# A change to a kernel

A Trainium2 kernel in raw Bass. Each change is traced through the code before it is run; then its result is given, and at the end why.

## The inputs

From the reference program:

~~~python
D_MODEL = 1024
BATCH = 1
SEQ = 512
DEPTH = 1
DEC_BATCH = 8
DEC_SEQ = 16
PAST_LEN = 512
CHUNK = 64
N_MEM = 256
EPS = 1e-6
GDN_HEADS = 4
GDN_DK = 128
GDN_DV = 128
GDN_CONV = 4
GDN_QK = GDN_HEADS * GDN_DK
GDN_V = GDN_HEADS * GDN_DV
GDN_CONV_DIM = 2 * GDN_QK + GDN_V
SC_DIM = 256
SC_GROUPS = 4
SC_CONV = 3
SB_HEADS = 4
SB_DH = 64
SB_W = SB_HEADS * SB_DH
SB_BLOCK = 128
D_MIX = GDN_V + SC_DIM + SB_W
IN_SIZES = (GDN_QK, GDN_QK, GDN_V, GDN_V, GDN_HEADS, GDN_HEADS,
            SC_DIM, SC_DIM, SC_DIM, SB_W, SB_W, SB_W)
D_IN = 2 * GDN_QK + 2 * GDN_V + 2 * GDN_HEADS + 3 * SC_DIM + 3 * SB_W
MEM_HEADS = 4
MEM_DH = 128
MEM_W = MEM_HEADS * MEM_DH
D_FF = 2816
FFN_CONV = 3
kernel_name = "hybrid_streaming_encoder_step"
F32 = jnp.float32
~~~

The reference program's inputs, by name, type and shape:

~~~text
x_prompt: float32 [1, 512, 1024]
x_sample: float32 [8, 16, 1024]
mem_prompt: float32 [1, 256, 1024]
state_gdn: float32 [1, 8, 4, 128, 128]
cache_gdn_conv: float32 [1, 8, 3, 1536]
cache_sc_conv: float32 [1, 8, 2, 256]
cache_sb_k: float32 [1, 8, 512, 4, 64]
cache_sb_v: float32 [1, 8, 512, 4, 64]
cache_mem_k: float32 [1, 8, 256, 4, 128]
cache_mem_v: float32 [1, 8, 256, 4, 128]
cache_ffn_conv: float32 [1, 8, 2, 2816]
norm_mix_g: float32 [1, 1024]
w_in: float32 [1, 1024, 3592]
gdn_conv_w: float32 [1, 4, 1536]
gdn_A_log: float32 [1, 4]
gdn_dt_bias: float32 [1, 4]
gdn_norm_g: float32 [1, 128]
sc_conv_w: float32 [1, 3, 256]
sc_norm_g: float32 [1, 256]
sb_norm_g: float32 [1, 256]
w_mix_out: float32 [1, 1024, 1024]
norm_mem_g: float32 [1, 1024]
mem_in_norm_g: float32 [1, 1024]
w_mq: float32 [1, 1024, 512]
w_mk: float32 [1, 1024, 512]
w_mv: float32 [1, 1024, 512]
mq_norm_g: float32 [1, 128]
mk_norm_g: float32 [1, 128]
w_mo: float32 [1, 512, 1024]
norm_ffn_g: float32 [1, 1024]
w_gate: float32 [1, 1024, 2816]
w_up: float32 [1, 1024, 2816]
ffn_conv_w: float32 [1, 3, 2816]
w_down: float32 [1, 2816, 1024]
~~~

## The kernel

This version passes the check below. Parts that the changes do not touch are left out, as marked.

~~~python
import concourse.bass as bass
from concourse import mybir
from contextlib import ExitStack
import math
F32 = mybir.dt.float32
F32R = mybir.dt.float32r
ALU = mybir.AluOpType
ACT = mybir.ActivationFunctionType
AX = mybir.AxisListType
P = 128
D_MODEL, SEQ, DEC_BATCH, DEC_SEQ, PAST_LEN = 1024, 512, 8, 16, 512
KD = D_MODEL // P
TOK = SEQ + DEC_BATCH * DEC_SEQ
PT = SEQ // P
NT = TOK // P
HALF = TOK // 2
N_MEM, EPS = 256, 1e-6
HEADS, DK = 4, 128
GDN_DIM = 3 * HEADS * DK
SC_DIM, SB_W, SB_DH = 256, 256, 64
D_IN = 3592
D_FF = 2816
FT = D_FF // P
GAB = 2048
SCOL = GAB + 2 * HEADS
CKCOL = SCOL + 3 * SC_DIM + SB_W
PAD = 3
RMAX = 60.0
RING = 6
BLK = 2048
LEVELS = 7
BLOCK = 64
LM_RING = 12
X_PARTS = 4
SAMPLE_LEVELS = 4
LANE_SIZES = (("w8", 64), ("cacheT", 288), ("cacheS", 32), ("gmk", 128), ("gcw", 48), ("scw", 6), ("gout", 8), ("gmq", 1),
              ("dtb", 4), ("alog", 4))
LANE_AT = {}
LANES = 0
for _name, _n in LANE_SIZES:
    LANE_AT[_name] = (LANES, _n)
    LANES += _n
SCRATCH = 1024
EARLY = 1152
ARENA = 16512
R0 = ARENA
R1 = R0 + NT * D_MODEL * 4
R2 = R1 + 2 * KD * TOK * 4
RF = R2 + 5 * BLK * 4
R3 = R2 + 6 * BLK * 4
CQ = R3 + 16 * TOK * 4
KT = CQ + 2 * TOK * 4
YB = KT + 2 * TOK * 4
TILE = 2048
DEEP = 4
# ... lines 56 to 62 stand in the diff
    ctx = ExitStack()
    with ctx:
        at_r5 = [R5]
        def at(name, shape, offset, dt=F32):
            return nc.alloc_sbuf_tensor_at(name, shape, dt, offset=offset)
        def keep(name, shape, dt=F32):
            n = 4
            for s in shape[1:]:
                n *= s
            t = at(name, shape, at_r5[0], dt)
            at_r5[0] += (n + 31) // 32 * 32
            return t
        def sem(name):
            return ctx.enter_context(nc.semaphore(name))
        def spread(ap, axis, shape):
            return ap.unsqueeze(axis).to_broadcast(shape)
        xres = at("xres", [P, NT, D_MODEL], R0)
        mhi = at("mhi", [P, KD, N_MEM], EARLY, F32R)
        memT = at("memT", [P, KD, N_MEM], RF)
        mlo = at("mlo", [P, KD, N_MEM], RF, F32R)
        scr = [at(f"scr{n}", [P, HEADS, P], R0 + 2048 * n) for n in range(10)]
        att_a = [at(f"att_a{n}", [P, 640], R0 + 5152 * n) for n in range(DEEP)]
        att_m = [at(f"att_m{n}", [P, 648], R0 + 5152 * n + 2560 if n < 3 else MEMV) for n in range(DEEP)]
        att_t = [t[:, 0:640] for t in att_m]
        hhi = at("hhi", [P, KD, TOK], R1, F32R)
        hlo = at("hlo", [P, KD, TOK], R1 + KD * TOK * 4, F32R)
        junk_mk = at("junk_mk", [P, HEADS, P], R3)
        SLOT = (EARLY, EARLY + 4096, EARLY + 8192, MEMV - 4096, RF, RF + 4096,
                R3 + 12 * TOK * 4, R3 + 12 * TOK * 4 + 4096)
        kTs = [at(f"kTs{n}", [P, 2, 512], SLOT[(0, 1, 4, 5)[n % 4]]) for n in range(DEC_BATCH)]
        vraw = [at(f"vraw{n}", [P, 4, 256], SLOT[(2, 3, 6, 7)[n % 4]]) for n in range(DEC_BATCH)]
        qbl = at("qbl", [P, 2, DEC_BATCH, 32], EARLY + 12288)
        ovs = [at(f"ovs{n}", [P, P], EARLY + 14336 + 512 * n) for n in range(2)]
        XT = [at(f"XT{n}", [P, HEADS, P], EARLY + TILE * n) for n in range(NT)]
        qkD = [at(f"qkD{n}", [P, HEADS, P], EARLY + TILE * (NT + n) if n < 2 else RF + TILE * (n - 2)) for n in range(NT)]
        LT = [at(f"LT{n}", [P, HEADS, P], R5 + TILE * n) for n in range(NT)]
        BT = TILE // 2
        XTb = [at(f"XTb{n}", [P, HEADS, BLOCK], R0 + TILE * (1, 1, 3, 3, 5)[n] + BT * (n % 2)) for n in range(NT)]
        Xb = [at(f"Xb{n}", [P, HEADS, BLOCK], MEMV - 4096 + BT * n if n < PT else R0 + TILE * 5 + BT) for n in range(NT)]
        lmb = [at(f"lmb{n}", [P, HEADS, BLOCK], MEMV + BT * n if n < PT else CQ + BT * (n - PT)) for n in range(LM_RING)]
        stS = at("stS", [P, DEC_BATCH, HEADS, P], R1 + 20480)
        stP = [at(f"stP{n}", [P, HEADS, P], R1 + 20480 + 16384 + 2048 * n) for n in range(2)]
        mkraw = [at(f"mkraw{n}", [P, 2, 512], R1 + 12288 + 4096 * n if n < 7 else EARLY) for n in range(DEC_BATCH)]
        kmT = [at(f"kmT{n}", [P, HEADS, N_MEM], EARLY + 4096 * n if n < 3 else R5 + 3328 + 4096 * (n - 3) if n < 5
                  else R1 + 4096 * (n - 5)) for n in range(DEC_BATCH)]
        vmask = [at(f"vmask{n}", [P, DEC_BATCH, P], R5 + 4096 * n) for n in range(2)]
        apart_q, apart_w = [at("apart_q", [P, 2, HEADS, P], R1), at("apart_w", [P, 2, HEADS, P], R1 + 2 * TILE)]
        smp_vn, smp_o = [at(f"smp{n}", [P, HEADS, P], R1 + TILE * (4 + n)) for n in range(2)]
        rsrc = [at(f"rsrc{n}", [P, HEADS, P], CQ + TILE * n) for n in range(2)]
        sqG = [at(f"sqG{n}", [P, TOK], CQ + TOK * 4 * n) for n in range(2)]
        rG = [at(f"rG{n}", [P, TOK], KT + TOK * 4 * n) for n in range(2)]
        mxhi = at("mxhi", [P, KD, TOK], R3 + 4 * TOK * 4, F32R)
        mxlo = at("mxlo", [P, KD, TOK], R1, F32R)
        sqA = [at(f"sqA{n}", [P, TOK], EARLY + 2560 * n if n < 4 else RF + 2560 * (n - 4) if n < 7 else SLOT[3]) for n in range(8)]
        sumrow = at("sumrow", [P, TOK], EARLY + 4 * 2560)
        qdiag = [at(f"qdiag{n}", [P, HEADS, P], EARLY + TILE * n) for n in range(2)]
        gT = at("gT", [P, TOK], YB)
        sqM = [at(f"sqM{n}", [P, TOK], R3 + 30720 + 2560 * n) for n in range(HEADS)]
        qrow = at("qrow", [P, TOK], R3 + 30720 + 2560 * HEADS)
        wraw = [at(f"wraw{n}", [P, BLK], R2 + BLK * 4 * n) for n in range(3)]
        wlo = [at(f"wlo{n}", [P, BLK], R2 + BLK * 4 * n, F32R) for n in range(3)]
        whi_gate = at("whi_gate", [P, BLK], EARLY + 4096, F32R)
        whi = [at(f"whi{n}", [P, BLK], R2 + BLK * 4 * (3 + n), F32R) for n in range(2)]
        qkvz = at("qkvz", [P, 16, TOK], R3)
        cq = at("cq", [P, 2, TOK], CQ)
        cq_odd = [at(f"cq_odd{n}", [P, SEQ], o) for n, o in enumerate((R0 + 18016, R3 + 38912))]
        yb = at("yb", [P, 2, TOK], YB)
        kT = at("kT", [P, 2, TOK], KT)
        xT = at("xT", [P, KD, TOK], R3)
        sqx = [at(f"sqx{n}", [P, 2, TOK], EARLY + 5120 * n) for n in range(3)]
        xhi = at("xhi", [P, KD, TOK], R0, F32R)
        xlo = at("xlo", [P, KD, TOK], R3 + KD * TOK * 4, F32R)
        SQX = (0, 1, 2, 1)
        mrow = [at(f"mrow{n}", [P, D_MODEL], CQ + 4096 * n) for n in range(2)]
        rx = at("rx", [P, TOK], YB)
        rcol = at("rcol", [P, NT], YB + TOK * 4)
        qm = at("qm", [P, HEADS, TOK], R3)
        omhi = at("omhi", [P, HEADS, TOK], R3 + 10240, F32R)
        omlo = at("omlo", [P, HEADS, TOK], R3 + 20480, F32R)
        gmem = at("gmem", [P, D_MODEL], R3 + 30720)
# ... lines 143 to 182 left out
        T_AT = {"gate": (R0, R0 + 6144), "up": (RF, at_ones)}
# ... lines 184 to 234 left out
        s = {n: sem(n) for n in (
# ... lines 236 to 244 left out
            "quarters", "s_raw", "s_hi", "s_lo", *[f"t{n}_{k}" for n in ("raw", "hi", "lo") for k in ("gate", "up")],
# ... lines 246 to 309 left out
        def gu_block(kind, j):
            return B_GU[j][1 if kind == "up" else 0]
        def seventh(kind, j):
            return j - SEVEN[kind][0] + 1
# ... lines 314 to 334 left out
        SEVEN_BLOCKS = {gu_block(kind, j): (kind, j) for kind in SEVEN for j in SEVEN[kind]}
# ... lines 336 to 362 left out
        def _(pe):
# ... lines 364 to 1073 left out
            across_half(("gate", 0), B_GU[0][0], 0)
            turn_norm3(4)
            across_half(("up", 0), B_GU[0][1], 0)
# ... lines 1077 to 1079 left out
            across_half(("gate", 0), B_GU[0][0], 1)
            across_half(("up", 0), B_GU[0][1], 1)
            def seven(kind, j):
# ... lines 1083 to 1100 left out
                first = kind == "gate" and seventh(kind, j) == 1
# ... lines 1102 to 1113 left out
                use[name, 1, 1] = use[name, 1, 0] if kind == "up" else use[name, "p5"]
                ends[i] = ("bank", (name, 1, 0))
            for j in range(1, FT // 2):
                for kind in ("gate", "up"):
                    if j in SEVEN[kind]:
# ... lines 1119 to 1259 left out
        def _(pool):
# ... lines 1261 to 1324 left out
            for l in range(LEVELS):
                up = lmask[:, l + 1, :] if l < LEVELS - 1 else uptri[:, :]
                link(G.tensor_tensor(lmask[:, l, :], up, lmask[:, l, :], ALU.subtract))
# ... lines 1328 to 1332 left out
                link(G.tensor_tensor(newi[:, 0:16], newi[:, 0:16], newi[:, 16 * q:16 * q + 16], ALU.add))
            link(G.tensor_copy(newm[0:64, 96:112], newi[0:64, 0:16]))
            link(G.tensor_copy(newm[64:P, 112:128], newi[64:P, 0:16]))
            G.tensor_scalar(newi[:, :], newm[:, :], -1.0, 1.0, ALU.mult, ALU.add).then_inc(s["consts"], 1)
            past = [n for n in range(NI) if not is_sample(n)]
            for n in past:
                evacuated(pool, ("z", n, 0))
                for t, v in ((att_a, 0.0), (att_m, 1.0)):
                    own = t[n % DEEP][:, 512:640]
                    ins = sel(out=own, in_=own, compare_op=ALU.is_ge, fill=v, base=-1, pattern=[[-1, P]], channel_multiplier=1)
                ins.then_inc(s["past_ready"], 1)
            def decays(i):
                pool.wait_ge(s["dt_ready"], i + 1)
                if i >= 2:
                    pool.wait_ge(s["lt_ready"], i - 1)
                G.tensor_tensor(scr[8 + i % 2][:, :, :], scr[4 + i % 2][:, :, :],
                                spread(tri(i)[:, :], 1, [P, HEADS, P]), ALU.mult).then_inc(s["dtu_ready"], 1)
            def level_mask(n):
                l, i = LM_ORDER[n]
                if n >= LM_RING:
                    filled(pool, ("Y",) + LM_ORDER[n - LM_RING])
                G.tensor_tensor(lmb[n % LM_RING][:, :, :], LTb[i][:, :, :], spread(lmask[:, l, upper], 1, [P, HEADS, BLOCK]),
                                ALU.mult).then_inc(s["lm_ready"], 1)
            filled(pool, ("z", NI - 1, 0))
            decays(0)
            for i in range(NT):
                if i + 1 < NT:
                    decays(i + 1)
                else:
                    filled(pool, ("grow", PT))
                    for n in range(PT, PT + 2):
                        level_mask(n)
                pool.wait_ge(s["lb_ready"], i + 1)
                link(G.tensor_tensor(XTb[i][:, :, :], LTb[i][:, :, :], spread(lmask[:, 0, upper], 1, [P, HEADS, BLOCK]), ALU.mult))
                G.tensor_tensor(XTb[i][:, :, :], spread(bident[:, :], 1, [P, HEADS, BLOCK]), XTb[i][:, :, :], ALU.subtract)\
                    .then_inc(s["xt0_ready"], 1)
                if i < PT:
                    level_mask(i)
            for n in range(PT + 2, len(LM_ORDER)):
                level_mask(n)
                if n == 15:
                    for j in range(NT):
                        ins = G.memset(XT[j][:, :, :], 0.0)
                    ins.then_inc(s["xt_zero"], 1)
            passed(pool, B_SB)
            G.memset(apart_w[:, :, :, :], 0.0)
            G.memset(apart_q[:, :, :, :], 0.0).then_inc(s["apart_zero"], 1)
            for i in B_OUT[0]:
                cut_lo(i)
            evacuated(pool, ("vn", PT))
            for h in range(HEADS):
                if h >= 2:
                    filled(pool, ("dSs", h - 2, 1))
                G.tensor_tensor(vmask[h % 2][:, :, :], spread(smp_vn[:, h, :], 1, [P, DEC_BATCH, P]),
                                spread(own8[:, :], 2, [P, DEC_BATCH, P]), ALU.mult).then_inc(s["vm_ready"], 1)
            for n, f in enumerate(GN):
                if n == 0:
                    filled(pool, ("oT", 0))
                pool.wait_ge(s["yhi_ready"], n + 1)
                G.tensor_tensor(mxlo[:, f, :], mixed(f), mxhi[:, f, :].bitcast(F32), ALU.subtract)\
                    .then_inc(s["ylo_ready"], 1)
            passed(pool, B_MV[1])
            for n in range(2):
                ins = G.memset(pz[n][:, :, :, :], 0.0)
            ins.then_inc(s["pz_ready"], 1)
            for n in range(3):
                for g in range(2):
                    evacuated(pool, ("norm3", n, g))
            for k in range(2):
                G.tensor_tensor(xq[0, k][:, :, :], quarter(hhi, 0, k).bitcast(F32), quarter(hlo, 0, k).bitcast(F32), ALU.add)\
                    .then_inc(s["quarters"], 1)
            def weight_sums(kind, j):
                i, t = gu_block(kind, j), traw[kind]
                pool.wait_ge(w_loaded[i % 3], 16 * (i // 3 + 1))
                passed(pool, gu_block(kind, j - 1))
                w = wv(wraw, i)
                G.tensor_tensor(t[:, 0], corner(w, 0, 1), corner(w, 0, 0), ALU.subtract)
                G.tensor_tensor(corner(w, 0, 1), corner(w, 1, 1), corner(w, 0, 1), ALU.subtract).then_inc(s["traw_" + kind], 1)
                pool.wait_ge(s["traw_" + kind], 2 * seventh(kind, j) - 1)
                link(G.tensor_tensor(t[:, 1], corner(w, 1, 1), t[:, 0], ALU.subtract))
                G.tensor_tensor(t[:, 2], corner(w, 1, 0), t[:, 1], ALU.subtract).then_inc(s["traw_" + kind], 1)
            pool.wait_ge(s["s_raw"], 4)
            weight_sums("up", 1)
            for j in SEVEN["gate"]:
                weight_sums("up", j)
        @block.scalar
        def _(act_e):
            V = nc.scalar.activation
            e = act_e
            chain = [0]
            def link(ins):
                chain[0] += 1
                ins.then_inc(s["act_chain"], 1)
                e.wait_ge(s["act_chain"], chain[0])
            def cut_hi(i):
                e.wait_ge(w_loaded[i % 3], 16 * (i // 3 + 1))
                if i == B_GU[0][0]:
                    filled(e, ("ms", PT, 1))
                elif i >= 2:
                    passed(e, i - 2)
                kind, j = SEVEN_BLOCKS.get(i, (None, 0))
                if kind:
                    e.wait_ge(s["traw_" + kind], 2 * seventh(kind, j) - 1)
                V(wv(whi, i), wv(wraw, i), ACT.Copy).then_inc(s["w_hi_ready"], 1)
                if kind:
                    e.wait_ge(s["traw_" + kind], 2 * seventh(kind, j))
                    V(thi[kind][:, :, :, :], traw[kind][:, :, :, :], ACT.Copy).then_inc(s["thi_" + kind], 1)
            def rstd(col, n=1, width=D_MODEL, sem="rstd_ready"):
                link(V(stat[:, 1, col:col + n], stat[:, 0, col:col + n], ACT.Ln, bias=epsc[:, :], scale=1.0 / width))
                V(stat[:, 2, col:col + n], stat[:, 1, col:col + n], ACT.Exp, scale=-0.5).then_inc(s[sem], 1)
            def hi_part(kind, n, dst):
                for g in range(2):
                    b = filled(e, (kind, n, g))
                    V(dst[:, :, half64(g)], eighths(b), ACT.Copy).then_inc(s["h_hi_ready"], 1)
            LN_EXP = "natural_log_exp_and_others"
            e.preload_act_table_set(LN_EXP)
            e.wait_ge(s["eps_ready"], 1)
            e.wait_ge(s["gains_loaded"], 16)
            def token_hi(p):
                e.wait_ge(s[f"x_loaded{p}"], 16)
                for k in (2 * p, 2 * p + 1):
                    V(xhi[:, k, :], xT[:, k, :], ACT.Copy, scale=gains[:, 0, k:k + 1]).then_inc(s["xhi_ready"], 1)
            def token_square(p):
                if p == 3:
                    e.wait_ge(s["sqs_ready"], 2)
                V(sqx[SQX[p]][:, :, :], xT[:, 2 * p:2 * p + 2, :], ACT.Square).then_inc(s["sqx_ready"], 1)
            token_hi(0)
            e.wait_ge(w_loaded[0], 16)
            V(whi[0][:, BLK // 2:BLK], wraw[0][:, BLK // 2:BLK], ACT.Copy).then_inc(s["w_hi_ready"], 1)
            token_square(0)
            token_hi(1)
            token_square(1)
            token_hi(2)
            token_hi(3)
            cut_hi(1)
            token_square(2)
            token_square(3)
            cut_hi(B_CQ)
            for h in range(2):
                b = filled(e, ("rx", h))
                ins = V(rx[:, h * HALF:(h + 1) * HALF], bank[b][:, 0:HALF], ACT.Ln, bias=epsc[:, :], scale=1.0 / D_MODEL)
                ins.then_inc(bank_free[b], 1)
            evacuated(e, ("rx", 1))
            V(rx[:, :], rx[:, :], ACT.Exp, scale=-0.5).then_inc(s["rx_ready"], 1)
            for k in range(KD):
                e.wait_ge(s["hf_ready"], k + 1)
                V(hhi[:, k, :], xT[:, k, :], ACT.Copy).then_inc(s["hhi_ready"], 1)
            b = filled(e, ("rcol", 0))
            V(rcol[:, :], bank[b][:, 0:8 * NT].rearrange("p (t e) -> p t e", e=8)[:, :, 0], ACT.Copy).then_inc(bank_free[b], 1)
            evacuated(e, ("rcol", 0))
            for t in range(NT):
                b = filled(e, ("ck", 0, t))
                V(ckv[:, t, :], bank[b][:, :], ACT.Copy, scale=rcol[:, t:t + 1]).then_inc(bank_free[b], 1)
            e.wait_ge(s["small_loaded"], 16)
            e.wait_ge(s["mrow_loaded"], 32)
            for n in range(2):
                ins = V(mrow[n][:, :], mrow[n][:, :], ACT.Square, accum_out=stat[:, 0, n:n + 1])
            link(ins)
            rstd(0, 2, sem="mk_rstd")
            def gate(ct):
                e.wait_ge(s["conv_done"], ct + 3)
                V(cb[ct % 2][:, PAD:PAD + TOK], qkvz[:, ct, :], ACT.Sigmoid).then_inc(s["sig_ready"], 1)
            def conv_half(ct, key, h):
                t = cb[ct % 2]
                b = filled(e, key)
                if h == 0:
                    V(t[:, PAD:PAD + HALF], bank[b][:, 0:HALF], ACT.Copy).then_inc(bank_free[b], 1)
# ... lines 1500 to 1574 left out
            for u, (name, i, c, h) in enumerate(UNITS):
# ... lines 1576 to 1600 left out
                if h == 1 and ct >= 1:
                    gate(ct - 1)
# ... lines 1603 to 1608 left out
            gate(11)
# ... lines 1610 to 1838 left out
            def act_hi(n):
# ... lines 1840 to 1842 left out
                elif n >= LEAD:
                    filled(e, (("up", FT // 2 - 1), 1, 1))
                else:
                    passed(e, gu_block("gate", SEVEN["gate"][-1]))
                evacuated(e, (("up", k // 2), k % 2, 0))
                evacuated(e, (("up", k // 2), k % 2, 1))
                V(act_slots(n)[0], act[:, k, :], ACT.Copy).then_inc(s["ahi_ready"], 1)
            def first_tap(ct):
                t, out, w = cb[ct % 2], act[:, ct, :], fcw[:, ct, 0:1]
                for h in range(2):
                    evacuated(e, (("gate", ct // 2), ct % 2, h))
# ... lines 1854 to 1862 left out
            for j in range(FT // 2):
                if j in SEVEN["gate"]:
                    first_copy("gate", j, v1)
# ... lines 1866 to 1868 left out
                if j > 0:
                    cut_hi(gu_block("up", j))
                for c in range(2):
                    ct = 2 * j + c
                    if j in SEVEN["gate"]:
# ... lines 1874 to 1877 left out
                    if ct == 0:
                        for c0 in range(2):
                            conv_half(c0, (("gate", 0), c0, 0), 0)
                        norm_hi("norm3", 4)
                        for c0 in range(2):
                            conv_half(c0, (("gate", 0), c0, 1), 1)
                    elif ct >= 2:
                        to_conv(ct, [(("gate", j), c, h) for h in range(2)])
                if j in SEVEN["up"]:
                    first_copy("up", j, u1)
# ... lines 1888 to 1895 left out
                if j == 0:
                    filled(e, (("gate", 0), 1, 1))
# ... lines 1898 to 1913 left out
        def _(dve):
# ... lines 1915 to 2417 left out
            def weight_sums(kind, j):
# ... lines 2419 to 2421 left out
                if kind == "gate" and seventh(kind, j) == 1:
# ... lines 2423 to 2447 left out
            def up_rest(j):
                name = ("up", j)
# ... lines 2450 to 2465 left out
            def gate_conv(ct):
                for h in range(2):
                    evacuated(dve, (("gate", ct // 2), ct % 2, h))
                taken = ct - 2 * SEVEN["gate"][0] + 1 if ct // 2 in SEVEN["gate"] else None
                conv(cb[ct % 2], act[:, ct, :], fcw[:, ct, :], 3, fcst[:, ct, :], 2, taken).then_inc(s["ffn_conv"], 1)
            def gate_rest(j):
                name = ("gate", j)
# ... lines 2473 to 2476 left out
                for c, h, t in ((0, 0, v1), (0, 1, v3), (1, 0, v2)):
                    b = filled(dve, (name, c, h))
                    to_conv(c, h, t, b).then_inc(bank_free[b], 1)
                    if (c, h) == (0, 1) and j in SEVEN["up"]:
                        weight_sums_lo("up", j)
                if j + 1 in SEVEN["gate"]:
                    weight_sums("gate", j + 1)
# ... lines 2484 to 2486 left out
            for j in range(FT // 2):
                if j in SEVEN["gate"]:
                    add_p6(("gate", j), v1, v2)
                if j > 0:
                    cut_lo(gu_block("up", j))
                if j in SEVEN["gate"]:
                    add_p7(("gate", j), v2, v3)
                if j in SEVEN["up"] and j not in SEVEN["gate"]:
                    weight_sums_lo("up", j)
                if j in SEVEN["gate"]:
                    gate_rest(j)
                else:
# ... lines 2499 to 2501 left out
                    if j + 1 in SEVEN["gate"]:
                        weight_sums("gate", j + 1)
                if j in SEVEN["up"]:
                    add_p6(("up", j), u1, u2)
                cut_lo(28 + 2 * j)
                if j in SEVEN["up"]:
                    add_p7(("up", j), u2, u3)
                if j + 1 in SEVEN["gate"]:
                    weight_sums_lo("gate", j + 1)
# ... lines 2511 to 2513 left out
                if j in SEVEN["up"]:
                    up_rest(j)
                else:
                    for c in range(2):
                        ct = 2 * j + c
                        dve.wait_ge(s["ffn_silu"], ct + 1)
                        for h in range(2):
                            b = filled(dve, (("up", j), c, h))
# ... lines 2522 to 2594 left out
~~~

## The check

Each version is built for the chip and then run in the instruction-level simulator with its race detector on. The run must end, and the outputs must be finite and agree with the reference within bounds. A version can fail by a data race, a semaphore race, a deadlock, NaN or inf, wrong values, a read of memory that it has not written, or a refusal by the build. The simulator fills memory that was never written with NaN and refuses most reads of bytes that still belong to an earlier tile. The race detector takes semaphore waits and drains, with what follows from them, as order. Queue order serves between TensorE's matmuls and transposes, except in the row-tile case below; on another engine it does not order a compute instruction's write after an earlier compute instruction's read, whatever the distance. It also counts as data races, when nothing orders them, two engines on one PSUM bank and 32-partition quadrant, reads included; two matmuls from different row tiles of one tiling mode into one bank and quadrant; and two Pool instructions in which different Q7 cores both read or both write the same 16 partitions, the cores being counted from each operand's start partition. A wait on an engine's compute instruction covers its earlier compute instructions. Most reads of SBUF or PSUM bytes last written under another tensor's name are refused, padding included.

## Change 1, to the kernel above

~~~diff
--- before.py
+++ after.py
@@ -56,7 +56,7 @@
 FIRST = 3
 WARM = 18
 LEAD = 2
-SEVEN = {"gate": range(2, 11), "up": range(1, 11)}
+SEVEN = {"gate": range(1, 11), "up": range(1, 11)}
 R5 = R3 + FT * TOK * 4
 MEMV = R5 + NT * 2048 + 2 * TOK * 4 + HEADS * N_MEM * 4
 def hybrid_step(nc, A, O):
~~~

### Trace

1. The single hunk changes `SEVEN["gate"]` from `range(2, 11)` to `range(1, 11)`. Gate block j = 1 joins the seven-product scheme. `seventh("gate", j)` moves from j - 1 to j, `SEVEN_BLOCKS` gains `gu_block("gate", 1)`, and every loop or test over `SEVEN["gate"]` shifts. This touches the `traw`/`thi` sums of gate at `T_AT["gate"]`, the semaphores `traw_gate` and `traw_up`, the `wraw` slots, the PE's seven-product code and the post-processing branches. No tile or name is added at this line.

2. Gate counts on DVE. At j = 0 the else branch has `if j + 1 in SEVEN["gate"]: weight_sums("gate", j + 1)`, so gate 1 gets its sums there; j = 1..9 reach the same call in `gate_rest`. That makes ten calls for gates 1..10, one each. ACT's `cut_hi` waits for `2 * seventh(kind, j) - 1`, which is 1 for gate 1, 3 for gate 2 and 19 for gate 10, the natural count if each call adds two. The body of DVE's `weight_sums` is partly left out, but the numbering follows `seventh`, so no count conflict is visible.

3. Gate lows on DVE: `if j + 1 in SEVEN["gate"]: weight_sums_lo("gate", j + 1)` is also called at j = 0, once. `add_p6`, `add_p7` and `gate_rest` run at j = 1 by membership tests. The first-use guards `seventh(kind, j) == 1` move to j = 1 with the range; what they wait for is left out, so whether R0 is free that early is not decided by printed lines.

4. Sums for up on Pool. The tail is `weight_sums("up", 1)` followed by `for j in SEVEN["gate"]: weight_sums("up", j)`. Before, the loop ran 2..10, so up 1..10 each got one call. Now it runs 1..10, so the calls are up 1, up 1, 2, ..., 10: eleven calls. Does anything suppress or delay the second up 1 call? Its waits are `w_loaded[i % 3]` at the same value, already met, and `passed(pool, gu_block("up", 0))`, already met. Nothing stops it.

5. First call of up 1, with corners w00, w01, w10, w11. It writes t0 = w01 - w00, then corner (0,1) = w11 - w01 with `traw_up` going to 1. It waits for 1, links t1 = w11 - t0, then writes t2 = w10 - t1 with `traw_up` going to 2.

6. Second call. It writes t0 from the already altered corner, (w11 - w01) - w00, and puts corner (0,1) back to w11 - (w11 - w01), about w01, with `traw_up` at 3. Its `wait_ge(s["traw_up"], 2 * 1 - 1)` asks for 1 and holds nothing. Then t1 and t2 are rewritten, and the count reaches 4.

7. Who reads those bytes meanwhile? ACT's `cut_hi` for up 1 waits for `traw_up` at 1 and copies all of `wraw` into `whi`; then at 2 it copies `traw["up"]` into `thi["up"]`. Pool's second call waits on no ACT semaphore such as `w_hi_ready` or `thi_up`. Its writes of corner (0,1) and of t0, t1, t2 are therefore unordered with ACT's reads of the same SBUF bytes. Could ACT's copies be ordered before them by `passed(pool, gu_block("up", 0))`? That is progress of the previous up block on PE, already demanded by the first call, before ACT could read the sums. It does not close the pair.

8. A pair inside Pool as well: the first call's last instruction reads `t[:, 1]`, and the second call's linked instruction writes `t[:, 1]`. Between them no wait reaches that last instruction's increment to 2; the wait is for 1. The Trainium skill's GPSIMD page says consecutive Pool instructions are not a barrier between cores, and the check takes no queue order for a write after an earlier read here. This is a race regardless of ACT's timing.

9. Later counts: `cut_hi` for up 2 waits for 3 and 4, which the duplicate already supplies, so ACT can read up 2's raw corners and sums before Pool makes them, again unordered. Pool's own wait for up 2 (3) is stale too. Values would be wrong as well. The increments all come from one engine in order, so they are not themselves ambiguous. No printed wait asks for more than the extra increments give, so no hang follows.

10. Weighing: the duplicate `weight_sums("up", 1)` is certain, and its unordered accesses occur with the first up block of the scheme, before outputs can be compared. A hidden first-use wait for gate could instead stall, but no printed line shows that. The forecast is a data race on `traw["up"]` and the `wraw` corner.

Verdict before the run: it fails with a data race (chance of passing: 3 in 100).

### Result

The version failed with a data race.

~~~text
RaceCondition: Single-core race (core 0)
READ(traw_up_265) without proper synchronization with prior op WRITE(traw_up_265) which is Pool instruction #159, but this READ is only synchronized with Pool instructions through #157.
Prior Instruction I-7718 :  PL TensorTensor wait:S[bank_full7]>=33 out=[dt.float32@traw_up_265_set:[[1536, 128], [1, 512]]] in=[dt.float32@wraw2_182_set+128:[[2048, 128], [256, 4], [1, 128]], dt.float32@wraw2_182_set:[[2048, 128], [256, 4], [1, 128]]] op=AluOpType.subtract 
Current Instruction I-7721 :  PL TensorTensor wait:S[traw_up]>=1 out=[dt.float32@traw_up_265_set+512:[[1536, 128], [1, 512]]] in=[dt.float32@wraw2_182_set+1152:[[2048, 128], [256, 4], [1, 128]], dt.float32@traw_up_265_set:[[1536, 128], [1, 512]]] op=AluOpType.subtract  update:S[pool_chain]++1
~~~

## Trying a fix

Steps 4 and 6 found it: the duplicate up 1 call writes `traw_up` in Pool #159, and its `traw_up` wait for 1 is stale, so I-7721 is ordered only through #157. One call per up block must remain; looping over `SEVEN["up"]` ties the calls to that range.

~~~diff
--- before.py
+++ after.py
@@ -1413,6 +1413,5 @@
                 G.tensor_tensor(t[:, 2], corner(w, 1, 0), t[:, 1], ALU.subtract).then_inc(s["traw_" + kind], 1)
             pool.wait_ge(s["s_raw"], 4)
-            weight_sums("up", 1)
-            for j in SEVEN["gate"]:
+            for j in SEVEN["up"]:
                 weight_sums("up", j)
         @block.scalar
~~~

Pool then sums up 1 to 10 once each, so `traw_up` reaches 2 per block and each wait for `2 * seventh(kind, j) - 1` counts its own corner write again. No space is added. The remaining risk is gate 1: its first-use guards over R0 and its seven-product code on PE are left out, and a stall or a second race there could have been hidden. The printed counts for gate fit, so passing is likelier. Chance of passing: 77 in 100.

The patched version passed the check.

The pass confirms that one call per up block cures the fault, with no order added and nothing of the change given up. Gate 1 stays in the scheme, and the stall or second race that the forecast feared in left-out lines did not show; that fear was a guess. The patched version was not run on a chip. No further printed place needs mending.

## Why change 1 failed

A wait for at least a count that earlier increments have already met gives order after those increments, but none after a later one. Before the change, the loop's start at 2 kept it clear of the separate call for up 1.

On a chip: the GPSIMD page's stale-read hazard concerns partitions a different core wrote; both operands here cover the same 128. The second call still corrupts the sums, from the altered corner: harm likely, not run.

The trace in hindsight. The forecast was right. Steps 4 and 6 decided it. The reported pair lies inside the second call, between its write of `t[:, 0]` and its read for `t[:, 1]`; steps 7 and 8 followed up other pairs, against ACT and against the first call's last read, which the message does not name. Step 8 also leans on the hazard between different Q7 cores, which does not fit operands that cover the same partitions; the check's own rule on queue order carries that step.

Step 9 holds in its counts: the duplicate supplies 3 and 4, so the waits for up 2 on ACT and on Pool cover nothing of up 2's own call. Only its "raw corners" is loose: the load brings the raw block, and ACT waits on `w_loaded` itself; the parts that Pool has yet to make are the sums and the rewritten corner.

Steps 2 and 3 rested partly on left-out lines for the first gate block; the patched version keeps gate 1 and passes, which settles that doubt for the check.

To carry over. When a range that selects blocks is changed, find every loop that borrows it for another kind of block, and count the calls per block against the semaphore value each call waits for.
